# A change to a kernel

A Trainium2 kernel in Tile for eight cores. Each change is traced through the code before it is run; then its result is given, and at the end why.

## The inputs

From the reference program:

~~~python
D_MODEL = 2048
BATCH = 1
SEQ = 512
DEPTH = 1
GRID_W = 64
CTX_LEN = 256
CHUNK = 128
ROWS_PER_CHUNK = CHUNK // GRID_W
MIX_W = D_MODEL
A_WIDTH = MIX_W // 2
A_HEADS = 8
A_HEAD_DIM = A_WIDTH // A_HEADS
B_WIDTH = MIX_W - A_WIDTH
B_HEADS = 4
B_DV = B_WIDTH // B_HEADS
B_DK = B_DV // 2
B_KEY_W = B_HEADS * B_DK
GATE_RANK = 16
GATE_TAU = 16.0
FFN_HIDDEN = -(-8 * D_MODEL // (3 * 256)) * 256
P_IN = 2 * A_WIDTH + 2 * B_KEY_W + 2 * B_WIDTH + 2 * GATE_RANK
EPS = 1e-6
kernel_name = 'hybrid_gmlp_gla_prefix_dit'
_drawn_inputs = setup_float32
def setup_float32(seed: int = 0) -> dict:
    key = jax.random.key(0)
    ks = iter(jax.random.split(key, 32))
    f32 = jnp.float32
    def nrm(shape, scale=1.0):
        return jax.random.normal(next(ks), shape, f32) * scale
    def gain(shape):
        return 1.0 + nrm(shape, 0.05)
    L = DEPTH
    return {
        'x': nrm((BATCH, SEQ, D_MODEL)),
        'c': nrm((BATCH, D_MODEL)),
        'ctx': nrm((BATCH, CTX_LEN, D_MODEL)),
        'c_ctx': nrm((D_MODEL,)),
        'w_mod': nrm((L, D_MODEL, 6 * D_MODEL), 0.5 * D_MODEL ** -0.5),
        'b_mod': nrm((L, 6 * D_MODEL), 0.01),
        'g_pre_mix': gain((L, D_MODEL)),
        'g_post_mix': gain((L, D_MODEL)),
        'g_pre_ffn': gain((L, D_MODEL)),
        'g_post_ffn': gain((L, D_MODEL)),
        'w_in': nrm((L, D_MODEL, P_IN), D_MODEL ** -0.5),
        'gmlp_ln_g': gain((L, A_WIDTH)),
        'gmlp_ln_b': nrm((L, A_WIDTH), 0.01),
        'gmlp_ws': nrm((L, A_HEADS, CHUNK, CHUNK), CHUNK ** -0.5),
        'gmlp_bs': gain((L, A_HEADS, CHUNK)),
        'gla_wd2_fwd': nrm((L, GATE_RANK, B_KEY_W), GATE_RANK ** -0.5),
        'gla_bd_fwd': nrm((L, B_KEY_W), 0.1),
        'gla_wd2_bwd': nrm((L, GATE_RANK, B_KEY_W), GATE_RANK ** -0.5),
        'gla_bd_bwd': nrm((L, B_KEY_W), 0.1),
        'gla_out_g': gain((L, B_WIDTH)),
        'w_out': nrm((L, MIX_W, D_MODEL), MIX_W ** -0.5),
        'w_ffn_in': nrm((L, D_MODEL, 2 * FFN_HIDDEN), D_MODEL ** -0.5),
        'w_ffn_out': nrm((L, FFN_HIDDEN, D_MODEL), FFN_HIDDEN ** -0.5),
    }
def setup_float32(seed=0):
    import zlib
    import numpy as np
    out = dict(_drawn_inputs(seed))
    spreads = {}
    factors = {'ctx': 2.773,
     'c_ctx': 4.233,
     'b_mod': 3.519,
     'g_post_mix': 3.499,
     'g_pre_ffn': 2.853,
     'g_post_ffn': 3.79,
     'gmlp_ln_g': 6.208,
     'gmlp_ln_b': 64.0,
     'gmlp_bs': 6.447,
     'gla_wd2_fwd': 3.473,
     'gla_bd_fwd': 8.0,
     'gla_wd2_bwd': 2.837,
     'gla_bd_bwd': 8.0,
     'gla_out_g': 6.951}
    for name, (base, spread) in spreads.items():
        noise = np.random.default_rng([zlib.crc32(name.encode()), seed]).standard_normal(out[name].shape)
        drawn = base * np.exp(spread * noise) if base else spread * noise
        out[name] = __import__('jax').numpy.asarray(drawn.astype(out[name].dtype))
    for name, factor in factors.items():
        out[name] = (out[name] * factor).astype(out[name].dtype)
    return out
def setup_inputs():
    return {k: jnp.asarray(v).astype(jnp.bfloat16) for k, v in setup_float32(0).items()}
~~~

## The kernel

This version passes the check below. Parts that the changes do not touch are left out, as marked.

~~~python
import contextlib
import numpy as np
import concourse.bass as bass
from concourse import mybir
BF = mybir.dt.bfloat16
F32 = mybir.dt.float32
AF = mybir.ActivationFunctionType
OP = mybir.AluOpType
ORDERED = {mybir.EngineType.Activation, mybir.EngineType.SP, mybir.EngineType.Pool, mybir.EngineType.PE}
RG = [list(range(8))]
D = 2048
KT = 16
# ... lines 13 to 18 left out
def _decay_tables():
    t = np.arange(128)
    tabs = np.zeros((128, 2, 640), np.float32)
    for d in range(2):
        def span(lo, hi):
            return ((t >= lo) & (t < hi)).astype(np.float32)
        for i in range(128):
            if d == 0:
                a = span(i + 1, 64) if i < 64 else span(64, i + 1)
                s = (i // 64) * 64
                b = span(i + 1, s + 32) if i < s + 32 else span(s + 32, i + 1)
                iq, ik = span(0, i + 1), span(i + 1, 128)
                m = (i // 32) * 32 + 16
                dd = span(m, i + 1) if i >= m else -span(i + 1, m)
            else:
                a = span(64, i) if i >= 64 else span(i, 64)
                s = (i // 64) * 64
                b = span(s + 32, i) if i >= s + 32 else span(i, s + 32)
                iq, ik = span(i, 128), span(0, i)
                m = (i // 32) * 32 + 16
                dd = span(i, m) if i < m else -span(m, i)
            tabs[:, d, i] = a
            tabs[:, d, 128 + i] = b
            tabs[:, d, 256 + i] = iq
            tabs[:, d, 384 + i] = ik
            tabs[:, d, 512 + i] = dd
    return tabs / 16.0
def _consts():
    ident = np.eye(128, dtype=np.float32)
    j = np.arange(128)[:, None]
    i = np.arange(128)[None, :]
    maskf = (j <= i).astype(np.float32)
    maskb = (j >= i).astype(np.float32)
# ... lines 52 to 67 stand in the diff
class Mem:
    def __init__(self, pool):
        self.pool, self.n = pool, 0
    def at(self, off, shape, dt, name):
        return self.pool.tile(list(shape), dt, name=name, tag=name, offset=off)
def kernel(tc, ins, outs):
    import ml_dtypes
# ... lines 75 to 77 left out
    ctab = nc.inline_tensor(_consts().astype(bf), name="ctab")
    ps_tab = np.zeros((8, 8, 128), np.float32)
# ... lines 80 to 82 left out
    pid = nc.sync.partition_id()
    dma = nc.sync.dma_start
    with tc.sbuf_pool(name="small", bufs=1) as sm, tc.sbuf_pool(name="big", bufs=1) as bigp, \
            tc.psum_pool(name="psum", bufs=8) as pp, contextlib.ExitStack() as order:
        order.enter_context(tc.manual_schedule(engines=ORDERED))
        def ps(shape, dt=F32):
            return pp.tile(list(shape), dt, name="ps", tag="ps")
        def t(shape, dt, name, bufs=None):
            if bufs:
                return sm.tile(list(shape), dt, name=name, tag=name, bufs=bufs)
            return sm.tile(list(shape), dt, name=name, tag=name)
        big = Mem(bigp)
        mm = nc.tensor.matmul
# ... lines 96 to 102 left out
        wm2 = big.at(R4, [128, 3, KT, 256], BF, "wm2")
        xT = big.at(R3, [128, KT, 768], BF, "xT")
        win = big.at(R2, [128, KT, 544], BF, "win")
        wug = big.at(R7, [128, KT, 256], BF, "wug")
# ... lines 107 to 114 left out
        cst = t([128, C_W], BF, "cst")
        rows = t([40, 128], BF, "rows")
        rowb = t([8, 128], BF, "rowb")
        ident = cst[:, C_ID:C_ID + 128]
        tabs = cst[:, C_TAB:C_TAB + 1280].rearrange("p (d m) -> p d m", d=2)
        wmod = ins["w_mod"]
        bmod = ins["b_mod"]
        xd, cd = ins["x"], ins["ctx"]
        wi = ins["w_in"]
        W_D, W_K, W_VV, W_V, W_Q = 0, 32, 160, 288, 416
        def ldw(dst0, n, src, parts=1):
            kn = KT // parts
            for p in range(parts):
                dma(out=win[:, kn * p:kn * p + kn, dst0:dst0 + n], in_=wi[0, 128 * kn * p:128 * kn * (p + 1), src].rearrange("(k p) c -> p k c", p=128))
        def ldm(kh, m):
            dma(out=wm1[kh][m][:], in_=wmod[0, 1024 * kh:1024 * kh + 1024, bass.ds(pid * 256 + 2048 * m, 256)].rearrange("(k p) c -> p k c", p=128))
        dma(out=xown[0:64, :], in_=xd[0, bass.ds(pid * 64, 64), :])
# ... lines 132 to 138 stand in the diff
            dma(out=rowb[2 * m:2 * m + 2, :], in_=bmod[0, bass.ds(pid * 256 + 2048 * m, 256)].rearrange("(h p) -> h p", p=128))
        dma(out=rowb[4:6, :], in_=ins["g_pre_mix"][0, bass.ds(pid * 256, 256)].rearrange("(h p) -> h p", p=128))
        dma(out=rowb[6:7, :], in_=ins["gla_out_g"][:, bass.ds(pid * 128, 128)])
        dma(out=rowb[7:8, :], in_=ins["gmlp_ln_g"][:, bass.ds(pid * 128, 128)])
        ldm(1, 0)
        ldm(1, 1)
        def ldk(h):
            dma(out=win[:, 8 * h:8 * h + 8, W_K:W_K + 128], in_=wi[0, 1024 * h:1024 * h + 1024, bass.ds((pid // 2) * 128 + 2560, 128)].rearrange("(k p) c -> p k c", p=128))
        ldk(0)
        wd2s = t([32, 256], BF, "wd2s")
        nc.vector.memset(wd2s[:], 0.0)
        bd = t([1, 256], BF, "bd")
        ws = t([128, 128], BF, "ws")
# ... lines 152 to 166 stand in the diff
        half_t = t([128, 4], F32, "half_t")
        nc.vector.memset(half_t[:], -0.5)
# ... lines 169 to 183 stand in the diff
        cc = c1.__enter__()
        s_mod, s_ss = cc.sems[0:2]
        s_x = cc.sems[2:6]
        lnexp = lambda: nc.scalar.preload_act_table_set("natural_log_exp_and_others")
        lnexp()
        ss = t([96, 2], F32, "ss")
        nc.scalar.activation(junk[:], xown[:, 0:1024], AF.Square, accum_out=ss[:, 0:1])
        nc.vector.tensor_tensor_reduce(out=junk2[:], in0=xown[:, 1024:2048], in1=xown[:, 1024:2048], scale=1.0, scalar=0.0, op0=OP.mult, op1=OP.add, accum_out=ss[:, 1:2])
        ms = t([96, 1], F32, "ms")
        nc.vector.tensor_tensor(out=ms[:], in0=ss[:, 0:1], in1=ss[:, 1:2], op=OP.add)
        rs = t([96, 1], F32, "rs")
        nc.scalar.activation(rs[:], ms[:], AF.Ln, scale=1.0 / D, bias=eps_t[0:96, :])
        nc.scalar.activation(rs[:], rs[:], AF.Exp, scale=-0.5)
        diag = t([96, 96], BF, "diag")
        nc.vector.tensor_scalar(out=diag[:], in0=ident[0:96, 0:96], scalar1=rs[:], scalar2=None, op0=OP.mult)
# ... lines 199 to 202 left out
        kD = [big.at(R6 + 8192 + 4096 * d, [128, 4, 4, 128], BF, "kD%d" % d) for d in range(2)]
        for d in range(2):
            for z in (kA, kB, kD):
                nc.gpsimd.memset(z[d][:], 0.0)
        pcr = ps([128, 32], BF)
        nc.tensor.transpose(pcr[:], rows[0:32, :], ident[0:32, 0:32])
# ... lines 209 to 215 stand in the diff
            for k in range(4):
                mm(px[:, k, :], lhsT=xown[:, 128 * (4 * q + k):128 * (4 * q + k) + 128], rhs=diag[:], start=True, stop=True)
            if q % 2 == 0:
                nc.vector.tensor_copy(xsb[q][:], px[:])
            else:
                nc.scalar.copy(xsb[q][:], px[:])
# ... lines 222 to 225 left out
        prb = ps([128, 8], BF)
        nc.tensor.transpose(prb[:], rowb[:], ident[0:8, 0:8])
        colb = t([128, 8], F32, "colb")
        nc.vector.tensor_copy(colb[:], prb[:])
        pm = [[ps([128, 2]) for h in range(2)] for m in range(2)]
        for kh in range(2):
            for m in (0, 1):
                for h in range(2):
                    for k in range(8):
                        mm(pm[m][h][:], lhsT=wm1[kh][m][:, k, 128 * h:128 * h + 128], rhs=cs[:, :, 8 * kh + k], start=(kh == 0 and k == 0), stop=(kh == 1 and k == 7))
        msend = t([128, 2, 2, 2], F32, "msend")
        b1 = t([128, 2], F32, "b1")
        nc.vector.tensor_scalar(out=b1[:], in0=colb[:, 2:4], scalar1=1.0, scalar2=None, op0=OP.add)
        for h in range(2):
            nc.vector.tensor_scalar(out=msend[:, h, 1, :], in0=pm[0][h][:], scalar1=colb[:, h:h + 1], scalar2=None, op0=OP.add)
            nc.vector.tensor_scalar(out=msend[:, h, 0, :], in0=pm[1][h][:], scalar1=b1[:, h:h + 1], scalar2=colb[:, 4 + h:5 + h], op0=OP.add, op1=OP.mult)
# ... lines 242 to 246 left out
        dma(out=wd2s[0:16, 0:128], in_=ins["gla_wd2_fwd"][0, :, bass.ds((pid // 2) * 128, 128)])
        dma(out=wd2s[16:32, 128:256], in_=ins["gla_wd2_bwd"][0, :, bass.ds((pid // 2) * 128, 128)])
        dma(out=bd[:, 0:128], in_=ins["gla_bd_fwd"][:, bass.ds((pid // 2) * 128, 128)])
        dma(out=bd[:, 128:256], in_=ins["gla_bd_bwd"][:, bass.ds((pid // 2) * 128, 128)])
        send_x(2)
        send_x(3)
# ... lines 253 to 259 stand in the diff
        dma(out=wug[:, :, 128:256], in_=wi[0, :, bass.ds(pid * 128 + 4096, 128)].rearrange("(k p) c -> p k c", p=128))
        dma(out=ws[:], in_=ins["gmlp_ws"][0, bass.ds(pid, 1), :, :].rearrange("o i j -> (o i) j"))
# ... lines 262 to 276 stand in the diff
            for (c0, c1_, w, s0, s1) in ((0, 256, 1, 64, 96), (256, 768, 0, 0, 64)):
                dst = xT[:, k, c0:c1_].rearrange("p (r c) -> p r c", r=8)
                sc, sh = modT[:, R, 4 * h + w:4 * h + w + 1], modT[:, R, 4 * h + 2 + w:4 * h + 3 + w]
                if w == 0 or k % 4 == 3:
                    nc.vector.tensor_scalar(out=dst, in0=src[:, :, s0:s1], scalar1=sc, scalar2=sh, op0=OP.mult, op1=OP.add)
                else:
                    nc.scalar.activation(dst, src[:, :, s0:s1], AF.Identity, scale=sc, bias=sh)
        GOFF = R5
        E1 = [big.at(GOFF + 4096 * d, [128, 4, 4, 128], BF, "E1%d" % d) for d in range(2)]
        EDq = [big.at(GOFF + 8192 + 1024 * d, [128, 4, 128], BF, "EDq%d" % d) for d in range(2)]
        EDk = [big.at(GOFF + 10240 + 1024 * d, [128, 4, 128], BF, "EDk%d" % d) for d in range(2)]
        qD = [big.at(GOFF + 12288 + 1024 * d, [128, 4, 128], BF, "qD%d" % d) for d in range(2)]
        qI = [big.at(GOFF + 14336 + 1024 * d, [128, 4, 128], BF, "qI%d" % d) for d in range(2)]
        kI = [big.at(GOFF + 16384 + 1536 * d, [128, 6, 128], BF, "kI%d" % d) for d in range(2)]
        kIN = [big.at(GOFF + 19456 + 1536 * d, [128, 6, 128], BF, "kIN%d" % d) for d in range(2)]
        scS = [big.at(GOFF + 22528 + 1024 * d, [128, 4, 128], BF, "scS%d" % d) for d in range(2)]
        Sf = [[big.at(GOFF + 28672 + 2048 * d + 512 * n, [128, 128], F32, "Sf%d%d" % (d, n)) for n in range(4)] for d in range(2)]
        Sb = [big.at(GOFF + 25600 + 1024 * d, [128, 4, 128], BF, "Sb%d" % d) for d in range(2)]
        Sc = [big.at(GOFF + 24576 + 512 * d, [128, 128], F32, "Sc%d" % d) for d in range(2)]
        EC = big.at(GOFF + 27648, [128, 2, 2, 128], BF, "EC")
        Dc = [big.at(GOFF + 28672 + 2048 * d, [128, 4, 128], F32, "Dc%d" % d) for d in range(2)]
        la = big.at(GOFF + 32768, [128, 6, 256], BF, "la")
        kT = big.at(GOFF + 35840, [128, 768], BF, "kT")
        vv = big.at(GOFF + 37376, [128, 6, 128], BF, "vv")
        qT = big.at(GOFF + 38912, [128, 512], BF, "qT")
        def proj(w0, c0, c1_):
            p = ps([128, c1_ - c0])
# ... lines 304 to 314 stand in the diff
                for g4 in range(4):
                    k = 4 * kk + g4
                    mm(pd[32 * g4:32 * g4 + 32, :], lhsT=win[:, k, W_D:W_D + 32], rhs=xT[:, k, c0:c1_], start=(kk == 0), stop=(kk == 3), tile_position=(0, 32 * g4))
        def kproj(kk):
            for (pd, c0, c1_) in ((pkc_, 0, 256), (pkx_, 256, 768)):
                for k in range(4 * kk, 4 * kk + 4):
# ... lines 321 to 327 stand in the diff
        nc.vector.tensor_copy(dT[:, 256:768], pdx[:])
        wd2 = t([128, 256], BF, "wd2")
        pwd = ps([128, 256])
        mm(pwd[:], lhsT=cst[0:32, C_REP:C_REP + 128], rhs=wd2s[:], start=True, stop=True)
        nc.scalar.copy(wd2[:], pwd[:])
        kproj(2)
        for pr in range(3):
            pl = ps([128, 2, 256])
            mm(pl[:], lhsT=ones[0:1, :], rhs=bd[:].unsqueeze(1).to_broadcast([1, 2, 256]), start=True, stop=False)
            for c in range(2):
                n = 2 * pr + c
                mm(pl[:, c, :], lhsT=dT[:, 128 * n:128 * n + 128], rhs=wd2[:], start=False, stop=(c == 1))
            az = azs[pr]
            nc.scalar.activation(az[:], pl[:], AF.Abs)
            nc.scalar.activation(az[:], az[:], AF.Exp, scale=-1.0)
            nc.scalar.activation(az[:], az[:], AF.Ln, bias=1.0)
            nc.vector.scalar_tensor_tensor(out=la[:, 2 * pr:2 * pr + 2, :], in0=pl[:], scalar=0.0, in1=az[:], op0=OP.min, op1=OP.subtract)
# ... lines 345 to 348 left out
        nc.vector.tensor_scalar(out=qT[:], in0=pk[:], scalar1=128.0 ** -0.5, scalar2=None, op0=OP.mult)
        tot = t([128, 2, 6], F32, "tot")
# ... lines 351 to 354 left out
        def mul(o, a, b):
            nc.vector.tensor_tensor(out=o, in0=a, in1=b, op=OP.mult)
        def e1(d, n):
            pe = ps([128, 512])
            mm(pe[:], lhsT=la[:, 2 + n, 128 * d:128 * d + 128], rhs=tabs[:, d, 0:512], start=True, stop=True)
            nc.scalar.activation(E1[d][:, n, :, :].rearrange("p g i -> p (g i)"), pe[:], AF.Exp)
        def ed(d):
            pdd = ps([128, 4, 128])
            for n in range(4):
                mm(pdd[:, n, :], lhsT=la[:, 2 + n, 128 * d:128 * d + 128], rhs=tabs[:, d, 512:640], start=True, stop=True)
            nc.vector.tensor_scalar(out=Dc[d][:], in0=pdd[:], scalar1=CLAMP, scalar2=-CLAMP, op0=OP.min, op1=OP.max)
            nc.scalar.activation(EDq[d][:], Dc[d][:], AF.Exp)
            nc.scalar.activation(EDk[d][:], Dc[d][:], AF.Exp, scale=-1.0)
        def vtile(n):
            pv = ps([128, 256])
            c0 = 256 + 128 * n
            for k in range(KT):
                mm(pv[:], lhsT=xT[:, k, c0:c0 + 128], rhs=win[:, k, W_VV:W_VV + 256], start=(k == 0), stop=(k == KT - 1))
            nc.vector.tensor_copy(vv[:, 2 + n, :], pv[:, 0:128])
# ... lines 374 to 388 left out
        pt_ = ps([128, 2, 6])
        for d in range(2):
            for n in range(6):
                mm(pt_[:, d, n:n + 1], lhsT=la[:, n, 128 * d:128 * d + 128], rhs=cst[:, C_TOT:C_TOT + 1], start=True, stop=True)
        nc.scalar.activation(tot[:], pt_[:], AF.Exp)
        pc = ps([128, 2, 2, 128])
        for d in range(2):
            for n in range(2):
                mm(pc[:, d, n, :], lhsT=la[:, n, 128 * d:128 * d + 128], rhs=tabs[:, d, 384:512], start=True, stop=True)
# ... lines 398 to 402 left out
        pv = ps([128, 2, 128])
        for n in range(2):
            for k in range(KT):
                mm(pv[:, n, :], lhsT=xT[:, k, 128 * n:128 * n + 128], rhs=win[:, k, W_VV:W_VV + 128], start=(k == 0), stop=(k == KT - 1))
        nc.vector.tensor_copy(vv[:, 0:2, :], pv[:])
        ed(0)
        for n in range(4):
            e1(1, n)
        muls(0)
        vtile(0)
# ... lines 413 to 422 stand in the diff
            for n in need:
                nc.tensor.transpose(ptr[:, n, :], kI[d][:, n, :], ident)
# ... lines 425 to 445 stand in the diff
                for b in range(4):
                    mm(psc[:, n, 32 * b:32 * b + 32], lhsT=kD[d][:, n, b, :], rhs=qD[d][:, n, 32 * b:32 * b + 32], start=(n == 0 and b == 0), stop=False)
                for b in range(2):
                    q0 = 64 * b + (32 if d == 0 else 0)
                    mm(psc[:, n, q0:q0 + 32], lhsT=kB[d][:, n, b, :], rhs=qB[d][:, n, b, :], start=False, stop=False)
                ql = 64 if d == 0 else 0
                mm(psc[:, n, ql:ql + 64], lhsT=kA[d][:, n, :], rhs=qA[d][:, n, :], start=False, stop=(n == 3))
            msk = cst[:, C_MF + 128 * d:C_MF + 128 * d + 128].unsqueeze(1).to_broadcast([128, 4, 128])
            nc.vector.tensor_tensor(out=scS[d][:], in0=psc[:], in1=msk, op=OP.mult)
# ... lines 455 to 457 left out
        def ug(n):
            c0 = 256 + 128 * n
            def proj_t(j):
                p = ps([128, 128])
                for k in range(KT):
                    mm(p[:], lhsT=wug[:, k, 128 * j:128 * j + 128], rhs=xT[:, k, c0:c0 + 128], start=(k == 0), stop=(k == KT - 1))
# ... lines 464 to 466 left out
            yield
            p = proj_t(1)
            nc.scalar.activation(gh[:, n, :], p[:], AF.Tanh, scale=0.5)
            nc.vector.scalar_tensor_tensor(out=G[:, n, :], in0=gh[:, n, :], scalar=1.0, in1=p[:], op0=OP.add, op1=OP.mult)
            yield
        def steps(g, n=100):
            for _ in range(n):
                if next(g, "end") == "end":
                    return
        order.close()
        order.enter_context(tc.manual_schedule(engines=ORDERED | {mybir.EngineType.DVE}))
        st = t([128, 4, 6], F32, "st")
        def bn(n):
            nc.vector.bn_stats(st[:, n, :], vg[:, n, :])
        vtile(2)
# ... lines 482 to 490 stand in the diff
            ks = 1024 * h + 512 * q
            for (o, n, so) in (((0, 352, 0),), ((768, 352, 8 * HID),),
                               ((352, 352, 352),), ((1120, 288, 8 * HID + 352), (704, 64, 8 * HID + 640)))[part]:
                dma(out=wfih[h][:, 4 * q:4 * q + 4, o:o + n], in_=wf[0, ks:ks + 512, bass.ds(pid * HID + so, n)].rearrange("(k p) c -> p k c", p=128))
        def gated_ldwfi(*pieces):
            h, q, part = pieces[0]
            o = (0, 768, 352, 1120)[part]
            nc.gpsimd.memset(wfih[h][0:1, 4 * q:4 * q + 4, o:o + 1], 0.0)
            for p in pieces:
                ldwfi(*p)
        for p in ((0, 0, 0), (0, 0, 1)):
            ldwfi(*p)
        pw = ps([128, 128], BF)
        nc.tensor.transpose(pw[:], ws[:], ident)
# ... lines 505 to 516 stand in the diff
        mm(pb[:], lhsT=lbrow[:], rhs=wsum[:], start=True, stop=False)
        mm(pb[:], lhsT=ones[0:1, :], rhs=bs[:], start=False, stop=True)
        bsb = t([128, 128], F32, "bsb")
        nc.scalar.copy(bsb[:], pb[:])
        sums = t([128, 4, 4], F32, "sums")
        sg = t([128, 4, 9, 4], F32, "sg")
        nc.vector.memset(sg[:, :, 8, :], 0.0)
        nc.vector.memset(sg[:, :, 8, 0:4:3], EPS)
        for tt in range(4):
            nc.scalar.activation(t([128, 256], BF, "nj", bufs=2)[:], xres[:, tt, :], AF.Square, scale=D ** -0.5, accum_out=sums[:, tt, 3:4])
# ... lines 527 to 532 stand in the diff
        rsqrt(vr2[:], vr[:], 4)
        vn = t([128, 4, 128], BF, "vn")
        for n in range(4):
            nc.vector.tensor_scalar(out=vn[:, n, :], in0=vg[:, n, :], scalar1=mv[:, n, 0:1], scalar2=vr2[:, n:n + 1], op0=OP.subtract, op1=OP.mult)
        steps(ug(0))
        lnexp()
        po = ps([128, 4, 128])
        for n in (3, 2, 1, 0):
            for d in range(2):
                mm(po[:, n, :], lhsT=vv[:, 2 + n, :], rhs=scS[d][:, n, :], start=(d == 0), stop=False)
            for d in range(2):
# ... lines 544 to 556 stand in the diff
        nc.scalar.copy(ssm[:], pss[0:1, :])
# ... lines 558 to 585 stand in the diff
            nc.vector.scalar_tensor_tensor(out=oR[:, lo:hi, :].rearrange("p n i -> p (n i)"), in0=po[:, lo:hi, :].rearrange("p n i -> p (n i)"), scalar=outgh[:], in1=r, op0=OP.mult, op1=OP.mult)
            if lo == 0:
# ... lines 588 to 605 stand in the diff
        s3 = t([128, 4], F32, "s3")
        sg3 = t([128, 4, 8], F32, "sg3")
        def send_y(tt, cc, sem):
            inc = cc.remote_dma_broadcast_einops(yall[tt][:].rearrange("p r s c -> p r (s c)"), ab[:, tt, :, :].rearrange("p s c -> p (s c)"), remote_sem=sem, repeat="R p f -> S p R f")
            cc.wait_inc(sem, inc, acquire=[yall[tt][:]])
        def y_chain(tt, cc, sem_s, sem_h):
            py = ps([128, 256])
            for k in range(KT):
                mm(py[:], lhsT=yall[tt][:, k % 8, k // 8, :], rhs=wout[:, k, :], start=(k == 0), stop=(k == KT - 1))
            yield
            w = ws_[tt % 2]
            nc.vector.tensor_tensor(out=w[:], in0=py[:], in1=P1, op=OP.mult)
            j = t([128, 256], BF, "nj", bufs=2)
            nc.scalar.activation(j[:], py[:], AF.Square, scale=D ** -0.5, accum_out=sums[:, tt, 0:1])
            j = t([128, 256], BF, "nj", bufs=2)
            nc.scalar.activation(j[:], w[:], AF.Square, scale=D ** -0.5, accum_out=sums[:, tt, 1:2])
            j = t([128, 256], BF, "nk", bufs=1)
            nc.vector.tensor_tensor_reduce(out=j[:], in0=w[:], in1=xres[:, tt, :], scale=2.0 / D, scalar=0.0, op0=OP.mult, op1=OP.add, accum_out=sums[:, tt, 2:3])
            inc = cc.remote_dma_broadcast_einops(sg[:, tt, 0:8, :], sums[:, tt, :], remote_sem=sem_s, repeat="R p f -> S p R f")
            cc.wait_inc(sem_s, inc, acquire=[sg[:, tt, 0:8, :]])
            yield
            sr = t([128, 4], F32, "sr", bufs=2)
# ... lines 628 to 650 stand in the diff
        wfo = big.at(R3, [128, 44, 256], BF, "wfo")
        hida = [big.at((R5 + 11264 * i) if i < 3 else R4, [128, 44, 128], BF, "hida%d" % i) for i in range(4)]
        hown = [big.at(R5 + 33792 + 1536 * i, [128, 6, 128], BF, "hown%d" % i) for i in range(4)]
        ofin = [big.at((R7, R7 + 4096, R6 + 11776, R4 + 11264)[i], [128, 8, 256], BF, "ofin%d" % i) for i in range(4)]
        def ffn_in_tile(tt):
            def hmul(pq, off):
                for k in range(KT):
                    mm(pq, lhsT=wfih[k // 8][:, k % 8, off:off + 128], rhs=hall[tt][:, k // 2, k % 2, :], start=(k == 0), stop=(k == KT - 1))
            for i in range(5):
                pab = ps([128, 2, 128])
                hmul(pab[:, 0, :], 128 * i)
                yield
# ... lines 663 to 665 left out
                nc.vector.tensor_tensor(out=hown[tt][:, i, :], in0=sl[:], in1=pab[:, 1, :], op=OP.mult)
                yield
            pab = ps([128, 128])
# ... lines 669 to 671 left out
            nc.vector.tensor_tensor(out=hown[tt][64:128, 5, :], in0=sl[64:128, :], in1=pab[64:128, :], op=OP.mult)
            yield
# ... lines 674 to 679 left out
        with tc.collective(replica_groups=RG, shared_outs=[sg[:, :, 0:8, :]] + [r[:] for r in yall] + [h[:] for h in hall], sems=12) as cc:
            s_y, s_s, s_h = cc.sems[0:4], cc.sems[4:8], cc.sems[8:12]
            C = [y_chain(tt, cc, s_s[tt], s_h[tt]) for tt in range(4)]
            F = [ffn_in_tile(tt) for tt in range(4)]
            u2, u3 = ug(2), ug(3)
            A, B, Q, H, T = (lambda tt: next(C[tt]),) * 5
            send_y(0, cc, s_y[0])
            gated_ldwfi((1, 0, 0))
            gate(1)
            send_y(1, cc, s_y[1])
            steps(u2)
            gate(2)
            gated_ldwfi((1, 0, 1))
            send_y(2, cc, s_y[2])
# ... lines 694 to 705 stand in the diff
            T(0)
            gated_ldwfi((0, 0, 2), (0, 0, 3), (0, 1, 2))
            Q(1)
            B(2)
            A(3)
            H(1)
            steps(F[0], 1)
# ... lines 713 to 716 left out
            Q(2)
            H(2)
            steps(F[0], 2)
            Q(3)
# ... lines 721 to 725 left out
            wm3 = big.at(R7, [128, KT, 256], BF, "wm3")
            nc.gpsimd.memset(wm3[0:1, 0, 0:1], 0.0)
            dma(out=wm3[:], in_=wmod[0, :, bass.ds(pid * 256 + 2048 * 5, 256)].rearrange("(k p) c -> p k c", p=128))
            nc.gpsimd.memset(wfo[0:1, :, 0:1], 0.0)
            wfv = ins["w_ffn_out"][0].rearrange("(r h) c -> r h c", r=8)
            for r in range(8):
                dma(out=wfo[:, 5 * r:5 * r + 5, :], in_=wfv[r, 0:640, :].rearrange("(i p) c -> p i c", p=128))
            for j in range(4):
                for r in range(8):
# ... lines 735 to 753 stand in the diff
        def f_chain(tt, cc, sem_s, sem_o):
            po = ps([128, 256])
            for k in range(44):
                mm(po[:], lhsT=hida[tt][:, k, :], rhs=wfo[:, k, :], start=(k == 0), stop=(k == 43))
            yield
            j = t([128, 256], BF, "nj", bufs=2)
            nc.scalar.activation(j[:], po[:], AF.Square, accum_out=s3[:, tt:tt + 1])
            w = w3s[tt % 2]
            nc.vector.tensor_tensor(out=w[:], in0=po[:], in1=P3, op=OP.mult)
            inc = cc.remote_dma_broadcast_einops(sg3[:, tt, :].unsqueeze(2), s3[:, tt:tt + 1], remote_sem=sem_s, repeat="R p f -> S p R f")
            cc.wait_inc(sem_s, inc, acquire=[sg3[:, tt, :]])
            yield
            r3 = t([128, 1], F32, "r3", bufs=2)
            nc.vector.tensor_reduce(out=r3[:], in_=sg3[:, tt, :], axis=mybir.AxisListType.X, op=OP.add)
            nc.scalar.activation(r3[:], r3[:], AF.Ln, scale=1.0 / D, bias=eps_t[:])
            nc.scalar.activation(r3[:], r3[:], AF.Exp, scale=-0.5)
            ob = obs[tt]
            nc.vector.scalar_tensor_tensor(out=ob[:], in0=w[:], scalar=r3[:], in1=x1[:, tt, :], op0=OP.mult, op1=OP.add)
# ... lines 772 to 775 left out
            yield
            for p in parts:
                dma(out=out[0, 128 * tt + p.start:128 * tt + p.stop, :], in_=ofin[tt][p].rearrange("p r c -> p (r c)"))
            yield
        with tc.collective(replica_groups=RG, shared_outs=[sg3[:]] + [h[:] for h in hida] + [o[:] for o in ofin], sems=13) as cc:
# ... lines 781 to 788 left out
            for step in range(8):
                for tt in range(4):
                    if tt <= step < tt + 4:
                        next(O[tt])
~~~

## The check

Each version is built for the chip and then run in the instruction-level simulator with its race detector on. The run must end, and the outputs must be finite and agree with the reference within bounds. A version can fail by a data race, a semaphore race, a deadlock, NaN or inf, wrong values, a read of memory that it has not written, or a refusal by the build. The simulator fills memory that was never written with NaN and refuses most reads of bytes that still belong to an earlier tile. Tile gives a tile its slot at its first write; tiles of one tag take their slots in the order in which the code first writes them, while other ready work may be reordered; a deadlock over slots is found when the kernel is built. The race detector takes semaphore waits and drains, with what follows from them, as order. Queue order serves between TensorE's matmuls and transposes, except in the row-tile case below; on another engine it does not order a compute instruction's write after an earlier compute instruction's read, whatever the distance. It also counts as data races, when nothing orders them, two engines on one PSUM bank and 32-partition quadrant, reads included; two matmuls from different row tiles of one tiling mode into one bank and quadrant; and two Pool instructions in which different Q7 cores both read or both write the same 16 partitions, the cores being counted from each operand's start partition. A wait on an engine's compute instruction covers its earlier compute instructions. Most reads of SBUF or PSUM bytes last written under another tensor's name are refused, padding included.

## Change 1, to the kernel above

~~~diff
--- before.py
+++ after.py
@@ -52,16 +52,12 @@
     tot = np.full((128, 1), 1.0 / 16.0, np.float32)
     pad = np.zeros((128, 1), np.float32)
     rep = np.zeros((128, 128), np.float32)
-    e5 = np.zeros((128, 128), np.float32)
     for p in range(32):
         rep[p, np.arange(128) % 32 == p] = 1.0
-    for m in range(4):
-        e5[m, 32 * m:32 * m + 32] = 1.0
-    e5[4, 64:96] = 1.0
     return np.concatenate(
-        [ident, rep, e5, _decay_tables().reshape(128, -1), tot, pad,
+        [ident, rep, _decay_tables().reshape(128, -1), tot, pad,
          maskf, maskb], axis=1)
-C_ID, C_REP, C_E5, C_TAB = 0, 128, 256, 384
+C_ID, C_REP, C_TAB = 0, 128, 256
 C_TOT = C_TAB + 1280
 C_MF = C_TOT + 2
 C_W = C_MF + 256
@@ -132,7 +128,7 @@
         dma(out=xown[64:96, :], in_=cd[0, bass.ds(pid * 32, 32), :])
         dma(out=rows[0:16, :], in_=ins["c"][0, :].rearrange("(k p) -> k p", p=128))
         dma(out=rows[16:32, :], in_=ins["c_ctx"][:].rearrange("(k p) -> k p", p=128))
-        dma(out=cst[:, 0:384], in_=ctab[:, 0:384])
+        dma(out=cst[:, 0:256], in_=ctab[:, 0:256])
         ldm(0, 0)
         ldm(0, 1)
         for m in (0, 1):
@@ -152,15 +148,11 @@
         lbrow = t([1, 128], BF, "lbrow")
         bs = t([1, 128], BF, "bs")
         psel = t([8, 128], BF, "psel")
-        g3b = t([128, 256], BF, "g3b")
-        b2r = t([5, 256], BF, "b2r")
-        nc.vector.memset(b2r[:], 1.0)
-        g4r = t([4, 256], BF, "g4r")
-        nc.vector.memset(g4r[:], 1.0)
+        rowb2 = t([14, 128], BF, "rowb2")
         xres = t([128, 4, 256], BF, "xres")
         wout = t([128, KT, 256], BF, "wout")
         modT = t([128, 8, 8], F32, "modT")
-        mpar = t([128, 4, 256], F32, "mpar")
+        mpar = t([128, 2, 256], F32, "mpar")
         ssall = t([8, 512], BF, "ssall")
         eps_t = t([128, 1], F32, "eps_t")
         nc.vector.memset(eps_t[:], EPS)
@@ -169,15 +161,6 @@
         ones_t = t([128, 128], BF, "ones_t")
         nc.vector.memset(ones_t[:], 1.0)
         ones = ones_t[:]
-        mhl = [t([128, 256], BF, "mhl%d" % i) for i in range(2)]
-        for i in range(2):
-            nc.gpsimd.memset(mhl[i][:], 0.0)
-        selm = t([128, 4, 128], BF, "selm")
-        nc.gpsimd.memset(selm[:], 0.0)
-        for m in range(4):
-            if m < 3:
-                nc.gpsimd.memset(selm[32 * m:32 * m + 1, m, :], 1.0)
-            nc.gpsimd.memset(selm[32 * m:32 * m + 1, 3, :], 1.0)
         def rsqrt(dst, src, n=1):
             nc.gpsimd.tensor_tensor(out=dst, in0=src, in1=half_t[0:src.shape[0], 0:n], op=OP.pow)
         c1 = tc.collective(replica_groups=RG, shared_outs=[modT[:], ssall[:]] + [q[:] for q in xg], sems=6)
@@ -209,7 +192,6 @@
         cs = t([128, 2, KT], BF, "cs")
         nc.scalar.activation(cs[:].rearrange("p c k -> p (c k)"), pcr[:], AF.Silu)
         lnexp()
-        crep = t([128, KT, 32], BF, "crep")
         xch = []
         for q in range(4):
             px = ps([128, 4, 96])
@@ -253,7 +235,7 @@
         nc.gpsimd.memset(win[0:1, 8, W_K:W_K + 1], 0.0)
         ldk(1)
         ldw(W_Q, 128, bass.ds((pid // 2) * 128 + 2048, 128))
-        dma(out=cst[:, 384:C_W], in_=ctab[:, 384:C_W])
+        dma(out=cst[:, 256:C_W], in_=ctab[:, 256:C_W])
         ldw(W_VV, 128, bass.ds(pid * 128 + 3072, 128))
         ldw(W_V, 128, bass.ds(pid * 128 + 1024, 128))
         dma(out=wug[:, :, 0:128], in_=wi[0, :, bass.ds(pid * 128, 128)].rearrange("(k p) c -> p k c", p=128))
@@ -262,15 +244,14 @@
         dma(out=lbrow[:], in_=ins["gmlp_ln_b"][:, bass.ds(pid * 128, 128)])
         dma(out=bs[:], in_=ins["gmlp_bs"][0, bass.ds(pid, 1), :])
         dma(out=psel[:], in_=pstab[bass.ds(pid, 1), :, :].rearrange("o a b -> (o a) b"))
-        dma(out=b2r[0:4, :], in_=bmod[0, 4096:12288].rearrange("(m c) -> m c", c=2048)[:, bass.ds(pid * 256, 256)])
-        for m, nm in ((0, "g_post_mix"), (2, "g_pre_ffn")):
-            dma(out=g4r[m:m + 1, :], in_=ins[nm][:, bass.ds(pid * 256, 256)])
-        dma(out=g3b[:], in_=ins["g_post_ffn"][:, bass.ds(pid * 256, 256)].to_broadcast([128, 256]))
+        for m in range(4):
+            dma(out=rowb2[2 * m:2 * m + 2, :], in_=bmod[0, bass.ds(pid * 256 + 2048 * (m + 2), 256)].rearrange("(h p) -> h p", p=128))
+        for m, nm in enumerate(("g_post_mix", "g_pre_ffn", "g_post_ffn")):
+            dma(out=rowb2[8 + 2 * m:10 + 2 * m, :], in_=ins[nm][0, bass.ds(pid * 256, 256)].rearrange("(h p) -> h p", p=128))
         dma(out=xres[:], in_=xd[0, :, bass.ds(pid * 256, 256)].rearrange("(t p) c -> p t c", p=128))
         for m in range(3):
             dma(out=wm2[:, m, :, :], in_=wmod[0, :, bass.ds(pid * 256 + 2048 * (m + 2), 256)].rearrange("(k p) c -> p k c", p=128))
         dma(out=wout[:], in_=ins["w_out"][0, :, bass.ds(pid * 256, 256)].rearrange("(k p) c -> p k c", p=128))
-        nc.gpsimd.tensor_copy(crep[:], cs[:, 0, :].unsqueeze(2).to_broadcast([128, KT, 32]))
         for k in range(KT):
             R, h = k // 2, k % 2
             src = xg[k // 4][:, :, k % 4, :]
@@ -304,11 +285,11 @@
             for k in range(KT):
                 mm(p[:], lhsT=win[:, k, w0:w0 + 128], rhs=xT[:, k, c0:c1_], start=(k == 0), stop=(k == KT - 1))
             return p
-        pwm = ps([128, 384])
+        pwm = ps([128, 256])
         def warm(n):
             for i in range(n):
-                mm(pwm[:], lhsT=ident, rhs=cst[:, 0:384], start=True, stop=True)
-        warm(14)
+                mm(pwm[:], lhsT=ident, rhs=cst[:, 0:256], start=True, stop=True)
+        warm(20)
         pdx, pdc, pkx_, pkc_ = ps([128, 512]), ps([128, 256]), ps([128, 512]), ps([128, 256])
         def dproj(kk):
             for (pd, c0, c1_) in ((pdx, 256, 768), (pdc, 0, 256)):
@@ -321,7 +302,7 @@
                     mm(pd[:], lhsT=win[:, k, W_K:W_K + 128], rhs=xT[:, k, c0:c1_], start=(k == 0), stop=(k == KT - 1))
         kproj(0)
         kproj(1)
-        warm(13)
+        warm(18)
         for kk in range(4):
             dproj(kk)
         nc.scalar.copy(dT[:, 0:256], pdc[:])
@@ -413,10 +394,10 @@
         ed(1)
         vtile(1)
         muls(1)
-        pg4 = ps([128, 256])
-        mm(pg4[:], lhsT=cst[0:4, C_E5:C_E5 + 128], rhs=g4r[:], start=True, stop=True)
-        gsb = t([128, 256], F32, "gsb")
-        nc.scalar.copy(gsb[:], pg4[:])
+        prb2 = ps([128, 14], BF)
+        nc.tensor.transpose(prb2[:], rowb2[:], ident[0:14, 0:14])
+        colb2 = t([128, 14], F32, "colb2")
+        nc.vector.tensor_copy(colb2[:], prb2[:])
         def trans(d):
             ptr = ps([128, 8, 128], BF)
             need = [0, 1] + ([2, 3, 4] if d == 0 else [3, 4, 5])
@@ -425,21 +406,26 @@
             lo, hi = need[2], need[4] + 1
             nc.scalar.copy(kIN[d][:, 0:2, :], ptr[:, 0:2, :])
             nc.scalar.copy(kIN[d][:, lo:hi, :], ptr[:, lo:hi, :])
-        def states(d):
-            pkc = ps([128, 2, 128])
-            for n in range(2):
-                mm(pkc[:, n, :], lhsT=kIN[d][:, n, :], rhs=vv[:, n, :], start=True, stop=True)
-            pkx = ps([128, 4, 128])
-            corder = [0, 1] if d == 0 else [1, 0]
-            xorder = [0, 1, 2, 3] if d == 0 else [3, 2, 1, 0]
-            for n in xorder[0:3]:
-                mm(pkx[:, n, :], lhsT=kIN[d][:, 2 + n, :], rhs=vv[:, 2 + n, :], start=True, stop=True)
-            nc.scalar.copy(Sc[d][:], pkc[:, corder[0], :])
-            nc.vector.scalar_tensor_tensor(out=Sf[d][xorder[0]][:], in0=Sc[d][:], scalar=tot[:, d, corder[1]:corder[1] + 1], in1=pkc[:, corder[1], :], op0=OP.mult, op1=OP.add)
-            for ii, n in enumerate(xorder):
-                nc.gpsimd.tensor_copy(Sb[d][:, n, :], Sf[d][n][:])
-                if ii < 3:
-                    nc.vector.scalar_tensor_tensor(out=Sf[d][xorder[ii + 1]][:], in0=Sf[d][n][:], scalar=tot[:, d, 2 + n:3 + n], in1=pkx[:, n, :], op0=OP.mult, op1=OP.add)
+        def states():
+            corder = [[0, 1], [1, 0]]
+            xorder = [[0, 1, 2, 3], [3, 2, 1, 0]]
+            pkc, pkx = [], []
+            for d in range(2):
+                pkc.append(ps([128, 2, 128]))
+                for n in range(2):
+                    mm(pkc[d][:, n, :], lhsT=kIN[d][:, n, :], rhs=vv[:, n, :], start=True, stop=True)
+                pkx.append(ps([128, 4, 128]))
+                for n in xorder[d][0:3]:
+                    mm(pkx[d][:, n, :], lhsT=kIN[d][:, 2 + n, :], rhs=vv[:, 2 + n, :], start=True, stop=True)
+                nc.scalar.copy(Sc[d][:], pkc[d][:, corder[d][0], :])
+            for d in range(2):
+                nc.vector.scalar_tensor_tensor(out=Sf[d][xorder[d][0]][:], in0=Sc[d][:], scalar=tot[:, d, corder[d][1]:corder[d][1] + 1], in1=pkc[d][:, corder[d][1], :], op0=OP.mult, op1=OP.add)
+            for ii in range(4):
+                for d in range(2):
+                    n = xorder[d][ii]
+                    nc.gpsimd.tensor_copy(Sb[d][:, n, :], Sf[d][n][:])
+                    if ii < 3:
+                        nc.vector.scalar_tensor_tensor(out=Sf[d][xorder[d][ii + 1]][:], in0=Sf[d][n][:], scalar=tot[:, d, 2 + n:3 + n], in1=pkx[d][:, n, :], op0=OP.mult, op1=OP.add)
         def scores(d):
             psc = ps([128, 4, 128])
             for n in range(4):
@@ -482,9 +468,9 @@
         bn(0)
         bn(1)
         trans(0)
+        trans(1)
         vtile(3)
         bn(2)
-        trans(1)
         wf = ins["w_ffn_in"]
         wfih = [big.at(r, [128, 8, 2 * HID], BF, "wfi%d" % i) for i, r in enumerate((R1, R2))]
         def ldwfi(h, q, part):
@@ -505,12 +491,11 @@
         wsT = t([128, 128], BF, "wsT")
         wsum = t([1, 128], BF, "wsum")
         nc.vector.tensor_copy(wsT[:], pw[:])
-        states(0)
+        states()
         pws = ps([1, 128])
         mm(pws[:], lhsT=ones[:, 0:1], rhs=wsT[:], start=True, stop=True)
         nc.scalar.copy(wsum[:], pws[:])
         scores(0)
-        states(1)
         scores(1)
         bn(3)
         pb = ps([128, 128])
@@ -527,6 +512,8 @@
         mv = t([128, 4, 2], F32, "mv")
         for n in range(4):
             nc.vector.bn_aggr(mv[:, n, :], st[:, n, :])
+        outgh = t([128, 1], F32, "outgh")
+        nc.vector.tensor_scalar(out=outgh[:], in0=colb[:, 6:7], scalar1=0.5, scalar2=None, op0=OP.mult)
         vr = t([128, 4], F32, "vr")
         nc.vector.tensor_scalar(out=vr[:], in0=mv[:, :, 1], scalar1=EPS, scalar2=None, op0=OP.add)
         vr2 = t([128, 4], F32, "vr2")
@@ -544,13 +531,12 @@
                 mm(po[:, n, :], lhsT=Sb[d][:, n, :], rhs=qI[d][:, n, :], start=False, stop=(d == 1))
         sq = big.at(GOFF, [128, 512], BF, "sq")
         nc.scalar.activation(sq[:], po[:].rearrange("p n i -> p (n i)"), AF.Square)
-        pm2 = ps([128, 256])
-        mm(pm2[0:96, :], lhsT=cst[0:5, C_E5:C_E5 + 96], rhs=b2r[:], start=True, stop=False)
-        def mod2(lo, hi):
-            for k in range(lo, hi):
-                for m in range(3):
-                    mm(pm2[32 * m:32 * m + 32, :], lhsT=crep[:, k, :], rhs=wm2[:, m, k, :], start=False, stop=(k == KT - 1), tile_position=(0, 32 * m))
-        mod2(0, 3)
+        pmc = ps([128, 8])
+        def mod2(m, wt):
+            for h in range(2):
+                for k in range(KT):
+                    mm(pmc[:, 2 * m + h:2 * m + h + 1], lhsT=wt[:, k, 128 * h:128 * h + 128], rhs=cs[:, 0, k:k + 1], start=(k == 0), stop=(k == KT - 1))
+        mod2(0, wm2[:, 0, :, :])
         pss = ps([128, 512])
         mm(pss[:], lhsT=ones, rhs=sq[:], start=True, stop=True)
         ssm = big.at(GOFF + 6144, [1, 512], BF, "ssm")
@@ -558,28 +544,39 @@
         inc = cc.remote_dma_broadcast_einops(ssall[:], ssm[:], remote_sem=s_ss, repeat="R p f -> S (R p) f")
         cc.wait_inc(s_ss, inc, acquire=[ssall[:]])
         gated_ldwfi((0, 1, 0), (0, 1, 1))
+        mod2(1, wm2[:, 1, :, :])
+        mod2(2, wm2[:, 2, :, :])
+        mcol = t([128, 8], F32, "mcol")
+        P1c, S2c, A2c, P3c = [mcol[:, 2 * m:2 * m + 2] for m in range(4)]
+        P1, P3 = mpar[:, 0, :], mpar[:, 1, :]
+        dg = [t([128, 2, 128], BF, "dg%d" % i) for i in range(2)]
+        def row_bcast(dst, col):
+            for h in range(2):
+                nc.vector.tensor_scalar(out=dg[0][:, h, :], in0=ident, scalar1=col[:, h:h + 1], scalar2=None, op0=OP.mult)
+                nc.vector.scalar_tensor_tensor(out=dg[1][:, h, :], in0=ident, scalar=col[:, h:h + 1], in1=dg[0][:, h, :], op0=OP.mult, op1=OP.subtract)
+            pb_ = ps([128, 2, 128])
+            for h in range(2):
+                for i in range(2):
+                    mm(pb_[:, h, :], lhsT=ones, rhs=dg[i][:, h, :], start=(i == 0), stop=(i == 1))
+            nc.scalar.copy(dst, pb_[:].rearrange("p h c -> p (h c)"))
+        nc.vector.tensor_tensor(out=mcol[:, 0:6], in0=pmc[:, 0:6], in1=colb2[:, 0:6], op=OP.add)
+        nc.vector.tensor_tensor(out=P1c, in0=P1c, in1=colb2[:, 8:10], op=OP.mult)
+        oR = big.at(GOFF + 1024, [128, 4, 128], F32, "oR")
+        psr = ps([128, 512])
+        mm(psr[:], lhsT=psel[:], rhs=ssall[:], start=True, stop=True)
+        rb = big.at(GOFF + 3072, [128, 512], F32, "rb")
         pa = ps([128, 4, 128])
         for n in range(4):
             mm(pa[:, n, :], lhsT=vn[:, n, :], rhs=wsT[:], start=True, stop=True)
         a1 = vg
-        nc.vector.scalar_tensor_tensor(out=a1[:], in0=pa[:], scalar=colb[:, 7:8], in1=bsb[:].unsqueeze(1).to_broadcast([128, 4, 128]), op0=OP.mult, op1=OP.add)
-        mod2(3, KT)
-        mrow = t([128, 256], F32, "mrow")
-        nc.vector.tensor_tensor(out=mrow[0:96, :], in0=pm2[0:96, :], in1=gsb[0:96, :], op=OP.mult)
-        nc.vector.tensor_copy(mhl[0][0:96, :], mrow[0:96, :])
-        nc.vector.tensor_tensor(out=mhl[1][0:96, :], in0=mrow[0:96, :], in1=mhl[0][0:96, :], op=OP.subtract)
-        P1, S2, A2, P3 = [mpar[:, m, :] for m in range(4)]
-        oR = big.at(GOFF + 1024, [128, 4, 128], F32, "oR")
-        outgh = t([128, 1], F32, "outgh")
-        nc.vector.tensor_scalar(out=outgh[:], in0=colb[:, 6:7], scalar1=0.5, scalar2=None, op0=OP.mult)
-        psr = ps([128, 512])
-        mm(psr[:], lhsT=psel[:], rhs=ssall[:], start=True, stop=True)
-        rb = big.at(GOFF + 3072, [128, 512], F32, "rb")
         ab = t([128, 4, 2, 128], BF, "ab")
+        def mix(lo, hi):
+            nc.vector.scalar_tensor_tensor(out=a1[:, lo:hi, :], in0=pa[:, lo:hi, :], scalar=colb[:, 7:8], in1=bsb[:].unsqueeze(1).to_broadcast([128, hi - lo, 128]), op0=OP.mult, op1=OP.add)
         def gate(n):
             nc.vector.tensor_tensor(out=ab[:, n, 0, :], in0=a1[:, n, :], in1=uT[:, n, :], op=OP.mult)
             nc.vector.tensor_tensor(out=ab[:, n, 1, :], in0=oR[:, n, :], in1=G[:, n, :], op=OP.mult)
         for (lo, hi) in ((0, 1), (1, 4)):
+            mix(lo, hi)
             r = rb[:, 128 * lo:128 * hi]
             nc.scalar.activation(r, psr[:, 128 * lo:128 * hi], AF.Ln, scale=1.0 / 256.0, bias=eps_t[:])
             nc.scalar.activation(r, r, AF.Exp, scale=-0.5)
@@ -588,18 +585,13 @@
                 gate(0)
         nc.scalar.preload_act_table(AF.Gelu_apprx_tanh)
         steps(ug(1))
-        for h in range(2):
-            pmb = ps([128, 2, 256])
-            for m in range(2 - h):
-                for i in range(2):
-                    mm(pmb[:, m, :], lhsT=selm[:, 2 * h + m, :], rhs=mhl[i][:], start=(i == 0), stop=(i == 1))
-            nc.scalar.copy(mpar[:, 2 * h:2 * h + 2 - h, :], pmb[:, 0:2 - h, :])
+        row_bcast(P1, P1c)
+        nc.vector.scalar_tensor_tensor(out=A2c, in0=A2c, scalar=1.0, in1=colb2[:, 10:12], op0=OP.add, op1=OP.mult)
         yall = [big.at(R4 + 4096 * i, [128, 8, 2, 128], BF, "yall%d" % i) for i in range(4)]
         hall = [big.at(R4 + 16384 + 4096 * i, [128, 8, 2, 128], BF, "hall%d" % i) for i in range(4)]
         x1 = big.at(R6, [128, 4, 256], F32, "x1")
         N0 = R6 + 4096
         ws_ = [big.at(N0 + 1024 * i, [128, 256], F32, "w%d" % i) for i in range(2)]
-        h1s = [big.at(N0 + 2048 + 1024 * i, [128, 256], F32, "h1%d" % i) for i in range(2)]
         hbs = [big.at(N0 + 4096 + 512 * i, [128, 256], BF, "hb%d" % i) for i in range(2)]
         hss = [big.at(N0 + 5120 + 512 * i, [128, 256], BF, "hs%d" % i) for i in range(2)]
         sls = [big.at(N0 + 6144 + 512 * i, [128, 128], F32, "sl%d" % i) for i in range(3)]
@@ -628,23 +620,21 @@
             nc.vector.tensor_reduce(out=sr[:], in_=sg[:, tt, :, :].rearrange("p r f -> p f r"), axis=mybir.AxisListType.X, op=OP.add)
             q = t([128, 2], F32, "q", bufs=2)
             r1, r2 = t([128, 1], F32, "r1", bufs=2), t([128, 1], F32, "r2", bufs=2)
-            gp = nc.gpsimd
             rsqrt(r1[:], sr[:, 0:1])
-            gp.tensor_scalar(out=q[:, 0:1], in0=sr[:, 1:2], scalar1=r1[:], scalar2=sr[:, 2:3], op0=OP.mult, op1=OP.add)
-            gp.tensor_scalar(out=q[:, 1:2], in0=q[:, 0:1], scalar1=r1[:], scalar2=sr[:, 3:4], op0=OP.mult, op1=OP.add)
+            nc.vector.tensor_scalar(out=q[:, 0:1], in0=sr[:, 1:2], scalar1=r1[:], scalar2=sr[:, 2:3], op0=OP.mult, op1=OP.add)
+            nc.vector.tensor_scalar(out=q[:, 1:2], in0=q[:, 0:1], scalar1=r1[:], scalar2=sr[:, 3:4], op0=OP.mult, op1=OP.add)
             rsqrt(r2[:], q[:, 1:2])
             nc.vector.scalar_tensor_tensor(out=x1[:, tt, :], in0=w[:], scalar=r1[:], in1=xres[:, tt, :], op0=OP.mult, op1=OP.add)
             yield
-            h1 = h1s[tt % 2]
-            nc.vector.scalar_tensor_tensor(out=h1[:], in0=x1[:, tt, :], scalar=r2[:], in1=A2, op0=OP.mult, op1=OP.mult)
             hb = hbs[tt % 2]
-            nc.vector.tensor_tensor(out=hb[:], in0=h1[:], in1=S2, op=OP.add)
-            yield
-            ph = ps([128, 256], BF)
+            nc.vector.tensor_scalar(out=hb[:], in0=x1[:, tt, :], scalar1=r2[:], scalar2=None, op0=OP.mult)
+            yield
+            hs = hss[tt % 2]
+            ph = [ps([128, 128], BF) for h in range(2)]
             for h in range(2):
-                nc.tensor.transpose(ph[:, 128 * h:128 * h + 128], hb[:, 128 * h:128 * h + 128], ident)
-            hs = hss[tt % 2]
-            nc.scalar.copy(hs[:], ph[:])
+                nc.tensor.transpose(ph[h][:], hb[:, 128 * h:128 * h + 128], ident)
+            nc.vector.tensor_scalar(out=hs[:, 0:128], in0=ph[0][:], scalar1=A2c[:, 0:1], scalar2=S2c[:, 0:1], op0=OP.mult, op1=OP.add)
+            nc.scalar.activation(hs[:, 128:256], ph[1][:], AF.Identity, scale=A2c[:, 1:2], bias=S2c[:, 1:2])
             inc = cc.remote_dma_broadcast_einops(hall[tt][:].rearrange("p r h c -> p r (h c)"), hs[:], remote_sem=sem_h, repeat="R p f -> S p R f")
             cc.wait_inc(sem_h, inc, acquire=[hall[tt][:]])
             yield
@@ -694,12 +684,13 @@
             A(0)
             B(0)
             gated_ldwfi((1, 1, 0), (1, 1, 1))
+            next(u3)
+            Q(0)
             steps(u3)
             gate(3)
             send_y(3, cc, s_y[3])
             nc.scalar.preload_act_table(AF.Silu)
             A(1)
-            Q(0)
             B(1)
             H(0)
             A(2)
@@ -735,19 +726,12 @@
                     dma(out=wfo[16 * r:16 * r + 16, 40 + j, :], in_=wfv[r, 640 + 16 * j:656 + 16 * j, :])
             steps(F[0])
             steps(F[1], 2)
-            pm3 = ps([128, 256])
-            for k in range(KT):
-                m = k % 4
-                if k == 0:
-                    mm(pm3[0:32, :], lhsT=cst[0:5, C_E5 + 96:C_E5 + 128], rhs=b2r[:], start=True, stop=False, tile_position=(0, 0))
-                mm(pm3[32 * m:32 * m + 32, :], lhsT=crep[:, k, :], rhs=wm3[:, k, :], start=(0 < k < 4), stop=(k >= 12), tile_position=(0, 32 * m))
-            nc.vector.tensor_copy(mhl[0][:], pm3[:])
-            nc.vector.tensor_tensor(out=mhl[1][:], in0=pm3[:], in1=mhl[0][:], op=OP.subtract)
+            pmc = ps([128, 8])
+            mod2(3, wm3)
+            nc.vector.tensor_tensor(out=P3c, in0=pmc[:, 6:8], in1=colb2[:, 6:8], op=OP.add)
+            nc.vector.tensor_tensor(out=P3c, in0=P3c, in1=colb2[:, 12:14], op=OP.mult)
             steps(F[1], 3)
-            pmb = ps([128, 256])
-            for i in range(2):
-                mm(pmb[:], lhsT=selm[:, 3, :], rhs=mhl[i][:], start=(i == 0), stop=(i == 1))
-            nc.vector.tensor_tensor(out=P3, in0=pmb[:], in1=g3b[:], op=OP.mult)
+            row_bcast(P3, P3c)
             steps(F[1])
         w3s = [big.at(N0 + 1024 * i, [128, 256], F32, "w3%d" % i) for i in range(2)]
         obs = [big.at(N0 + 2048 + 512 * i, [128, 256], BF, "ob%d" % i) for i in range(4)]
~~~

### Trace

1. Hunks in order.
 - `_consts` drops `e5`; `C_TAB` 384→256. The `cst` DMAs split at 256.
 - `g3b`, `b2r`, `g4r`, `mhl`, `selm`, `crep` go; `rowb2` [14,128] arrives; `mpar` shrinks to two rows.
 - Seven `rowb2` DMAs replace the bias and gain loads.
 - `warm` uses 256 columns, counts 20 and 18.
 - `pg4`/`gsb` become `prb2`/`colb2`.
 - `states()` handles both directions; `trans(1)` moves before `vtile(3)`.
 - `outgh` moves up. `pm2` becomes `pmc` [128,8] with a new `mod2(m, wt)`.
 - `mcol`, `dg`, `row_bcast`, `mix` are new; `psr` goes before `pa`.
 - `y_chain`: `q` moves to VectorE, `h1s` goes, `ph` becomes two tiles, scale and shift are applied after the transpose.
 - `next(u3); Q(0)` come before the rest of `u3`.
 - `pm3`/`pmb` become `mod2(3, wm3)` and `row_bcast(P3, P3c)`.

2. Constants. Concatenated width is 128+128+1280+1+1+128+128 = 1667+127 = 1794; `C_W` = 256+1280+2+256 = 1794. The DMAs cover 0:256 and 256:1794 with no gap. `pwd` reads `C_REP` at 128:256, in the first piece. `pwm` and its rhs are both 256 wide. Every printed reader of `C_E5` is removed with it. Closed.

3. Is every row of `rowb2` written before `nc.tensor.transpose(prb2[:], rowb2[:], ident[0:14, 0:14])`? m=0..3 write rows 0:2, 2:4, 4:6, 6:8; the gains write 8:10, 10:12, 12:14. All 14 rows are filled, under that name. Each source is 256 elements viewed as 2×128, and the largest bias index is 7·256+2048·5+255 = 12287, inside 12288. The transpose writes 14 bf16 elements, an even, unit-step run, so the paired-word rule for 2-byte transposes is satisfied. `colb2` then has biases in 0:8, `g_post_mix` in 8:10, `g_pre_ffn` in 10:12, `g_post_ffn` in 12:14.

4. `states()`. It holds `pkc[0]`, `pkx[0]`, `pkc[1]`, `pkx[1]`: four of eight slots. Could a slot wait close a cycle? Their readers are the ScalarE `Sc` copies and VectorE `Sf` updates, which need only `kIN`, `vv`, `tot` and these matmuls, all earlier; `pw` is freed by the `wsT` copy just before on VectorE. No reader waits for a later TensorE instruction. First trip: d=0 n=0, d=1 n=3. Middle trip ii=1: n=1 and n=2. Last, ii=3: only the `Sb` copies for n=3 and n=0. Trips 0–2 write the next `Sf`, so each `Sf` is written once before its copy. `pkx[d]` lacks the last n, and it is never read.

5. Bank sharing in `states()`: ScalarE reads `pkc[d]` for `Sc[d]` and VectorE reads the same bank. The VectorE instruction takes `in0=Sc[d][:]`, so it waits for the ScalarE copy. Region overlap: `Sf[1]` covers GOFF+30720..32768, the bytes of `Dc[1]`. The `Dc` readers are the two exps in `ed(1)`, which come earlier in the code and whose results feed `muls(1)`; Tile's access tracking also covers overlapping tiles. `Sb` ends at 27648 where `EC` starts. The Pool copies all start at partition 0, so cores match.

6. `pmc` accumulation. Column 2m+h is opened with `start=(k == 0)` and closed at k=15 before the next column opens. Does the next start spoil the previous column? The Trainium skill's PSUM page states that `first_mm` clears the bits over the bank, not data, and only a group still open would be damaged. Groups run one after another: column 0 k=0..15, column 1, and so on to column 5. `pss` is another tile, thus another bank. The reader takes 0:6, all written. The rhs `cs[:, 0, k:k+1]` is one bf16 column of the `c` half, the same half that `crep` replicated.

7. The second `pmc = ps([128, 8])` rebinds the name that `mod2` closes over; both are in `kernel`'s scope, so `mod2(3, wm3)` writes columns 6:8 of the new tile, and `pmc[:, 6:8]` reads just those. Unwritten columns are not read. `wm3` is a tile and is indexed `wt[:, k, ...]` with matching shape.

8. Values. Chunks 2..5 are gate, shift, scale, gate. `P1c` = (mod+b)·`g_post_mix`; `S2c` = mod+b; `A2c` = (mod+b+1)·`g_pre_ffn`, where the old `e5[4, 64:96]` with the ones row supplied the 1; `P3c` = (mod+b)·`g_post_ffn`. All agree with the removed code.

9. `row_bcast`. `dg[0]` is diag(col) rounded to bf16, `dg[1]` the remainder. `ones` is [128,128], so each output row is the sum over partitions, i.e. col at every column. Per h: start at i=0, stop at i=1. Channel 128h+p lands in column 128h+p, as `py` needs. `P1` and `P3` are both written by ScalarE from one bank that no other engine reads. The second call's overwrite of `dg` follows matmul reads that Tile tracks.

10. `mix`/`gate`. `mix(0,1)` writes `a1[:, 0]` before `gate(0)`; `mix(1,4)` writes the rest before `gate(1)` in the collective. `a1` is `vg`, whose readers `bn` and `vn` are earlier. PSUM live there: `po`, `pmc`, `pss`, `psr`, `pa`, below eight. `pa` now follows `psr`, which waits for every core's `ssall`; each core sends `ssm` before it, needing only `sq` and `pss`. No cycle.

11. `y_chain`. Yields are still py / B / Q / H / T. `q` uses two fp32 pointer scalars of one dtype, legal on VectorE. `hb` = x1·r2; after transpose partition is channel, so `A2c[:, h:h+1]` and `S2c[:, h:h+1]` are the right per-partition operands. `ph[0]` is read by VectorE, `ph[1]` by ScalarE: separate tiles, separate banks, so no collision. The two halves fill 0:128 and 128:256 of `hs` before the broadcast, and Tile orders both writers. In code order `A2c` is finished before the second collective starts.

12. Does `Q(0)` before `send_y(3)` hang? It waits on `sg[:, 0]`, sent by every core's `B(0)`, which needs only `send_y(0)`; nothing of tile 3. `u3` has two yields, so `next(u3)` plus `steps(u3)` drains it. `r2` with two slots: the third is first written in `Q(2)`, after `H(0)` read the first. `sr`, `q` and `r1` are released inside Q. Two `ph` slots, one `py` and one open `pab` stay far below eight.

13. Later block: `steps(F[1], 2)` ends with no open `pab`; after `steps(F[1], 3)` one is open, plus `pb_`. `P3` is complete before `f_chain` reads it. The freed `h1s` bytes are next written by `obs` itself. Small-pool use shrinks.

14. Weighing: no step leaves a fault. The riskiest new access is the shared `pmc` bank with six starts, closed by `start=(k == 0), stop=(k == KT - 1)` running each column to its end; next is the split `ph`, closed by its two separate tiles. The forecast is a pass; the remaining risk lies in left-out lines that might name a removed tile.

Verdict before the run: it passes the check (chance of passing: 88 in 100).

### Result

The version passed the check.

## Why change 1 passed

A near version read memory that it had not written, or went out of bounds:

~~~text
concourse.bass_interp.WorkerFailure: Worker process crashed during simulation: 1 (exit code 1), 2 (exit code 1), 3 (exit code 1), 5 (exit code 1), 6 (exit code 1), 7 (exit code 1), 8 (exit code 1)
Worker 1 raised ValueError: rowb2_155: access pattern [[256, 4], [1, 256]] at element offset 0, with 2-byte elements, spans bytes [0, 512) of each partition, counted from the tensor's first byte there, but the tensor's bytes there are [0, 256). On trn2 a run past the end does not wrap into the next partition: it lands on whatever is allocated after the tensor in the same one. Keep the access inside the tensor, or allocate one tensor that covers the whole range
[cut]
~~~

From that version to this one:

~~~diff
--- before.py
+++ after.py
@@ -245,5 +245,6 @@
         dma(out=bs[:], in_=ins["gmlp_bs"][0, bass.ds(pid, 1), :])
         dma(out=psel[:], in_=pstab[bass.ds(pid, 1), :, :].rearrange("o a b -> (o a) b"))
-        dma(out=rowb2[0:8, :].rearrange("(m h) p -> m h p", h=2), in_=bmod[0, 4096:12288].rearrange("(m c) -> m c", c=2048)[:, bass.ds(pid * 256, 256)].rearrange("m (h p) -> m h p", h=2))
+        for m in range(4):
+            dma(out=rowb2[2 * m:2 * m + 2, :], in_=bmod[0, bass.ds(pid * 256 + 2048 * (m + 2), 256)].rearrange("(h p) -> h p", p=128))
         for m, nm in enumerate(("g_post_mix", "g_pre_ffn", "g_post_ffn")):
             dma(out=rowb2[8 + 2 * m:10 + 2 * m, :], in_=ins[nm][0, bass.ds(pid * 256, 256)].rearrange("(h p) -> h p", p=128))
~~~

The place where the near version broke is the load of the four bias chunks into `rowb2`, a [14, 128] bf16 tile with 256 bytes per partition. Each chunk is 256 elements and must fill two partitions. The near version did it in one DMA through `rowb2[0:8, :].rearrange("(m h) p -> m h p", h=2)`. That puts `h`, a partition step, in a later dim. The message shows it merged into `[[256, 4], [1, 256]]`: runs of 256 elements, 512 bytes against the row's 256.

The Trainium skill's DMA page gives the rule: a DMA takes the partition of its SBUF side from dim 0 only. The page and the message both say that a run past the row's end stays in the same partition, in whatever is allocated next.

The passing version writes `rowb2[2 * m:2 * m + 2, :]` for m=0..3. Dim 0 is then two partitions of one 128-element row, and the split into halves is on the DRAM side, in `rearrange("(h p) -> h p", p=128)`. The gains use the same form for rows 8:14. All 14 rows are thus written before `nc.tensor.transpose(prb2[:], rowb2[:], ident[0:14, 0:14])`.

On a chip. No chip run of this version is shown, and a pass in the simulator leaves that open.

The trace in hindsight. Step 3 came nearest: it counted the rows 0:2 to 12:14 and the last bias index 12287 correctly, but it did not test the destination pattern against the partition rule, which the near version broke. Step 14 named `pmc` as the riskiest access instead.

Step 12 is false in "which needs only `send_y(0)`": `B(0)` also reads `P1`, `xres` and the `py` made from `wout`. Those are local to the core, so the conclusion stands.

Step 5's link from `ed(1)` to `muls(1)` rests on a left-out body. Step 13's "ends with no open `pab`" assumes that no left-out line steps `F[1]` oddly. The pass settles, for the simulator, the doubts about slots, ordering and values.

To carry over. When a load is folded into rows of a small SBUF tile, check that the SBUF side moves between partitions in dim 0 alone and that each run fits the tile's row; do the blocking on the DRAM side or with separate DMAs.
